# A change to a kernel

A Trainium2 kernel in raw Bass. Each change is traced through the code before it is run; then its result is given, and at the end why.

## The inputs

From the reference program:

~~~python
D_MODEL = 1024
BATCH = 1
SEQ = 1024
DEPTH = 2
DEC_BATCH = 8
DEC_SEQ = 1
PAST_LEN = 1024
PAGE_SIZE = 128
S5_WIDTH = D_MODEL // 2
S5_GROUP = 16
S5_GROUPS = S5_WIDTH // S5_GROUP
S5_STATE = 64
MLSTM_WIDTH = D_MODEL - S5_WIDTH
MLSTM_HEAD_DIM = 128
MLSTM_HEADS = MLSTM_WIDTH // MLSTM_HEAD_DIM
MLSTM_CHUNK = 64
ATT_HEAD_DIM = 128
ATT_HEADS = D_MODEL // ATT_HEAD_DIM
ATT_KV_HEADS = 2
ATT_GROUP = ATT_HEADS // ATT_KV_HEADS
ATT_WIDTH = ATT_HEADS * ATT_HEAD_DIM
IDX_HEADS = 8
IDX_DIM = 64
TOPK_MAX = 256
Q_BLOCK = 128
D_FF = 4 * D_MODEL
EPS = 1e-6
IN0_SIZES = (S5_WIDTH, MLSTM_WIDTH, MLSTM_WIDTH, MLSTM_WIDTH, MLSTM_WIDTH, MLSTM_HEADS, MLSTM_HEADS)
IN1_SIZES = (ATT_WIDTH, ATT_KV_HEADS * ATT_HEAD_DIM, ATT_KV_HEADS * ATT_HEAD_DIM, IDX_HEADS * IDX_DIM, IDX_DIM, IDX_HEADS)
IN0_WIDTH = sum(IN0_SIZES)
IN1_WIDTH = sum(IN1_SIZES)
kernel_name = "hybrid_s5_mlstm_dsa_decoder_step"
~~~

The reference program's inputs, by name, type and shape:

~~~text
x_prompt: float32 [1, 1024, 1024]
x_sample: float32 [8, 1, 1024]
state_s5_re: float32 [8, 32, 64]
state_s5_im: float32 [8, 32, 64]
state_mlstm_c: float32 [8, 4, 128, 128]
state_mlstm_n: float32 [8, 4, 128]
state_mlstm_m: float32 [8, 4]
cache_k: float32 [80, 128, 2, 128]
cache_v: float32 [80, 128, 2, 128]
cache_kidx: float32 [80, 128, 64]
page_table: int32 [8, 8]
norm_mix: float32 [2, 1024]
norm_mlp: float32 [2, 1024]
norm_final: float32 [1024]
w_in0: float32 [1024, 2568]
s5_lam_re: float32 [32, 64]
s5_lam_im: float32 [32, 64]
s5_log_dt: float32 [32]
s5_b_re: float32 [32, 64, 16]
s5_b_im: float32 [32, 64, 16]
s5_c_re: float32 [32, 16, 64]
s5_c_im: float32 [32, 16, 64]
s5_d: float32 [512]
w_glu: float32 [512, 512]
b_glu: float32 [512]
b_igate: float32 [4]
b_fgate: float32 [4]
w_out0: float32 [1024, 1024]
w_in1: float32 [1024, 2120]
w_out1: float32 [1024, 1024]
w_up: float32 [2, 1024, 4096]
w_down: float32 [2, 4096, 1024]
~~~

## The kernel

This version passes the check below. Parts that the changes do not touch are left out, as marked.

~~~python
import math
from contextlib import ExitStack
import concourse.bass as bass
import concourse.mybir as mybir
F32 = mybir.dt.float32
F32R = mybir.dt.float32r
I32 = mybir.dt.int32
ALU = mybir.AluOpType
ACT = mybir.ActivationFunctionType
AX_X = mybir.AxisListType.X
P = 128
D = 1024
KT = D // P
T = 1024
B = 8
N = T + B
CHUNKS = 3
CH = N // CHUNKS
TB = T // P
FF_GROUPS = 4
EPS = 1e-6
# ... lines 22 to 48 left out
        self.sem = ctx.enter_context(nc.semaphore(name))
        self.base = 0
    def at(self, n):
        return n + self.base
    def passed(self, n):
        self.base += n
class Tiles:
    pass
class Machine:
    def __init__(self, ctx, nc, ins, outs):
        self.nc, self.ctx = nc, ctx
        self.ins, self.outs = ins, outs
        def sb(name, shape, dt=F32):
            return ctx.enter_context(nc.sbuf_tensor(name, shape, dt))
        self.left, self.mixed, self.ahead, self.right = ExitStack(), ExitStack(), ExitStack(), ExitStack()
        self.layer = 0
        self.resid = sb("resid", [P, KT, N])
        self.inv_rms = sb("inv_rms", [P, N])
        self.mark = sb("mark", [P, 4])
        self.ident = sb("ident", [P, P])
        self.ones = sb("ones", [P, P])
        self.w_hi = sb("w_hi", [P, 2, KT, P])
        self.w_lo = sb("w_lo", [P, 2, KT, P])
        self.w_raw = sb("w_raw", [P, 2, KT, P])
        self.raw = [self.w_raw[:, slot] for slot in range(2)]
        self.vec_rows = sb("vec_rows", [48, P])
        self.vecs = sb("vecs", [P, 48])
        self.g_mix = [self.vecs[:, 0:8], self.vecs[:, 8:16]]
# ... lines 77 to 82 stand in the diff
            return Signal(ctx, nc, name)
        self.w_loaded0 = signal("w_loaded0")
        self.w_loaded1 = signal("w_loaded1")
        self.unit_done = signal("unit_done")
        self.set_free = signal("set_free")
        self.consts_set = signal("consts_set")
        self.norm_g = signal("norm_g")
        self.w_split = signal("w_split")
        self.lo_ready = signal("lo_ready")
        self.sq_used = signal("sq_used")
        self.mean_part = signal("mean_part")
        self.sq_done = signal("sq_done")
        self.ssq_done = signal("ssq_done")
        self.mean_set = signal("mean_set")
        self.inv_done = signal("inv_done")
# ... lines 98 to 101 left out
        self.evac_a = signal("evac_a")
        self.evac_b = signal("evac_b")
        self.pe_a = signal("pe_a")
        self.pe_b = signal("pe_b")
        self.pe_c = signal("pe_c")
        self.pe_d = signal("pe_d")
        self.pe_e = signal("pe_e")
        self.act_a = signal("act_a")
# ... lines 110 to 112 left out
        self.dve_a = signal("dve_a")
        self.dve_b = signal("dve_b")
# ... lines 115 to 142 left out
    def tile(self, stack, name, shape, side="left"):
        return stack.enter_context(self.nc.sbuf_tensor(f"{name}{self.layer}", shape, F32, side=side))
def place_wide(m, name="proj", rows=20):
    m.proj = m.tile(m.right, name, [P, rows, N], side="right")
def place_in(m, layer):
    m.left.close()
    m.right.close()
    m.layer = layer
    m.last_width = 36 if layer == 0 else IDIM + IH
    if layer == 0:
        m.gates = m.tile(m.right, "gates", [36, 1, N], side="right")
        m.x_hi = m.tile(m.left, "in_x_hi", [P, KT, N])
        m.x_lo = m.tile(m.left, "in_x_lo", [P, KT, N])
# ... lines 156 to 162 stand in the diff
    m.last_lo = m.tile(m.left, "in_last_lo", [P, KT, m.last_width])
    if layer == 0:
        m.last_raw = m.tile(m.left, "in_last_raw", [P, KT, m.last_width])
        m.ring = [m.tile(m.left, f"in_ring{slot}_", [P, N]) for slot in range(2)]
# ... lines 167 to 180 left out
def place_out(m):
# ... lines 182 to 186 left out
    m.x_hi = m.tile(m.left, "out_x_hi", [P, KT, N])
    m.x_lo = m.tile(m.left, "out_x_lo", [P, KT, N])
    m.relu = m.sq = [m.tile(m.left, f"relu_{slot}_", [P, N])[:] for slot in range(2)]
def place_mlp(m):
    m.h_hi, m.h_lo = m.x_hi, m.x_lo
    m.x_hi, m.x_lo = m.next_hi, m.next_lo
def token_cols(n):
    return slice(n * CH, (n + 1) * CH)
def phase_load_x(m):
    nc = m.nc
    place_wide(m, "x_rows")
# ... lines 198 to 217 stand in the diff
            nc.gpsimd.memset(m.ident[:], 0.0)
            nc.gpsimd.memset(m.ones[:], 1.0)
            nc.gpsimd.memset(m.eps[:], EPS)
# ... lines 221 to 236 stand in the diff
                last.then_inc(m.pe_a.sem, 1)
            pe.wait_ge(m.dma_c.sem, m.dma_c.at(16))
            for k in range(KT):
# ... lines 240 to 251 stand in the diff
                               ("norm_final", 40, 8)):
                src = m.ins[name]
                src = src.rearrange("l (k p) -> (l k) p", p=P) if len(src.shape) == 2 else src.rearrange("(k p) -> k p", p=P)
                act.dma_start(m.vec_rows[r:r + n, :], src).then_inc(m.norm_g.sem, 16)
            def squares(n, x, t):
                act.drain()
                return nc.scalar.activation(sq[0:n], x, ACT.Square, accum_out=ssq[0:n, t:t + 1])
            act.wait_ge(m.dve_b.sem, m.dve_b.at(1))
# ... lines 260 to 274 stand in the diff
            V.memset(m.inv_rms[:, 0:1], 0.0).then_inc(m.set_free.sem, 2)
            V.memset(m.inv_rms[:, 1:2], 0.0).then_inc(m.unit_done.sem, 2)
            V.memset(m.inv_rms[:, 2:3], 0.0).then_inc(m.w_split.sem, 2)
# ... lines 278 to 308 stand in the diff
    sp.wait_ge(m.w_split.sem, m.w_split.at(2 * j + slot - 1))
    sp.dma_start(m.raw[slot], src).then_inc(w_loaded.sem, 16)
# ... lines 311 to 314 left out
def split_unit(pool, m, slot, j):
    w_loaded = m.w_loaded1 if slot else m.w_loaded0
    pool.wait_ge(w_loaded.sem, w_loaded.at(16 * j + 16))
    pool.wait_ge(m.unit_done.sem, m.unit_done.at(2 * j + slot - 1))
    split(pool, m, m.raw[slot], m.w_hi[:, slot], m.w_lo[:, slot]).then_inc(m.w_split.sem, 1)
def split(pool, m, x, hi, lo):
    one = m.ones[:, 0:x.shape[2]].unsqueeze(1).to_broadcast(list(x.shape))
    m.nc.gpsimd.tensor_tensor(parts(hi), x, one, ALU.mult)
    pool.drain()
    return m.nc.gpsimd.tensor_tensor(parts(lo), x, hi, ALU.subtract)
# ... lines 325 to 330 left out
def unit_matmuls(pe, m, slot, j, x_hi, x_lo, ready=None):
    banks = [m.ps[3 * slot + c][:, 0:CH] for c in range(CHUNKS)]
    pe.wait_ge(m.w_split.sem, m.w_split.at(2 * j + slot + 1))
    pe.wait_ge(m.set_free.sem, m.set_free.at(2 * j + slot + 1))
    for k in range(KT):
        if ready:
            ready(k)
        last = product_parts(m.nc, banks, m.w_hi[:, slot, k, :], m.w_lo[:, slot, k, :], x_hi[:, k], x_lo[:, k],
                             k == 0, k == KT - 1)
    last.then_inc(m.unit_done.sem, 1)
# ... lines 341 to 345 left out
def scaled_tile(act, m, x_hi, gain, k):
    return m.nc.scalar.mul(parts(x_hi[:, k, :]), m.resid[:, k, :], gain[:, k:k + 1]).then_inc(m.tiles_ready.sem, 1)
def low_tile(dve, m, x_hi, x_lo, gain, k, before=0):
# ... lines 349 to 351 left out
def square_tile(act, m, k, before=0):
    if k >= 3:
        act.wait_ge(m.sq_used.sem, m.sq_used.at(before * (KT - 1) + k - 2))
    m.nc.scalar.activation(m.sq[k % 2] if k else m.inv_rms[:], m.resid[:, k, :], ACT.Square).then_inc(m.sq_done.sem, 1)
def add_square(dve, m, k, before=0):
    dve.wait_ge(m.sq_done.sem, m.sq_done.at(before * KT + k + 1))
    if k:
        dve.drain()
        m.nc.vector.tensor_tensor(m.inv_rms[:], m.inv_rms[:], m.sq[k % 2], ALU.add).then_inc(m.sq_used.sem, 1)
def norm_ready(pe, m):
    def ready(k):
# ... lines 363 to 365 left out
def last_tile_act(act, m, gain):
    scaled_tile(act, m, m.x_hi, gain, KT - 1)
    square_tile(act, m, KT - 1)
    act.wait_ge(m.mean_set.sem, m.mean_set.at(1))
    m.nc.scalar.activation(m.inv_rms[:], m.inv_rms[:], ACT.Sqrt).then_inc(m.inv_done.sem, 1)
def last_tile_dve(dve, m, gain):
    low_tile(dve, m, m.x_hi, m.x_lo, gain, KT - 1)
    add_square(dve, m, KT - 1)
    for c in range(CHUNKS):
        dve.wait_ge(m.ssq_done.sem, m.ssq_done.at(c + 1))
        ins = m.nc.vector.tensor_scalar(m.inv_rms[:, token_cols(c)], m.ps[6 + c % 2][:, 0:CH], 1.0 / D, EPS, ALU.mult, ALU.add)
        if c == 0:
            ins.then_inc(m.mean_part.sem, 1)
    dve.drain()
    m.nc.vector.reciprocal(m.inv_rms[:], m.inv_rms[:]).then_inc(m.mean_set.sem, 1)
    dve.wait_ge(m.inv_done.sem, m.inv_done.at(1))
def first_units(pe, m):
    nc = m.nc
    tile_ready = norm_ready(pe, m)
    def ready(k):
        if k == KT - 2:
            pe.wait_ge(m.sq_used.sem, m.sq_used.at(KT - 1))
            for c in range(CHUNKS):
                if c == 2:
                    pe.wait_ge(m.mean_part.sem, m.mean_part.at(1))
                nc.tensor.matmul(m.ps[6 + c % 2][:, 0:CH], m.ones[:], m.inv_rms[:, token_cols(c)], start=True, stop=True
                                 ).then_inc(m.ssq_done.sem, 1)
        tile_ready(k)
    unit_matmuls(pe, m, 0, 0, m.x_hi, m.x_lo, ready=ready)
# ... lines 395 to 407 left out
        self.at = 0
    def take(self, *shape, parts=P):
        n = math.prod(shape)
        ap = self.flat[0:parts, self.at:self.at + n]
        self.at += n
        assert self.at <= self.flat.shape[1], self.at
        names = "abcd"[:len(shape)]
        spec = " ".join(names)
        return ap if len(shape) == 1 else ap.rearrange(f"p ({spec}) -> p {spec}", **dict(zip(names[1:], shape[1:])))
# ... lines 417 to 425 left out
    at = a.at
# ... lines 427 to 464 left out
    at = {}
# ... lines 466 to 473 left out
    for b, slot in enumerate(((11, 6), (12, 1), (12, 6), (13, 3), (15, 5), (16, 0), (16, 4), (17, 1))):
        put(*slot, "swap_in", b)
    for b, slot in enumerate(((12, 3), (13, 0), (13, 5), (14, 0), (16, 2), (16, 7), (17, 4), (17, 7))):
        put(*slot, "swap_out", b)
    for i, slot in enumerate(((14, 4), (14, 6), (15, 0), (15, 1), (15, 2), (17, 2), (17, 5), (17, 6), (18, 1), (18, 4),
                              (18, 6))):
# ... lines 480 to 483 left out
    order = [("lam", 0), ("s0", 0)]
    for slot in sorted(at):
        order += at[slot]
    return at, order, {task: n for n, task in enumerate(order)}
def phase_in0(m):
    nc = m.nc
    w_in = m.ins["w_in0"].rearrange("(k p) n -> p k n", p=P)
# ... lines 491 to 494 left out
    units = 20
# ... lines 496 to 498 left out
    C1 = 6.28125
    C2 = TWO_PI - C1
# ... lines 501 to 506 stand in the diff
        eng.wait_ge(m.side_done.sem, m.side_done.at(side_no[task] + 1))
    def free(*task):
# ... lines 509 to 517 left out
    with nc.Block() as block:
        @block.gpsimd
        def _(pool):
# ... lines 521 to 527 left out
            pool.drain()
            nc.gpsimd.affine_select(out=s.swap, in_=s.swap, compare_op=ALU.not_equal, fill=1.0, base=GS,
                                    pattern=[[-1, P]], channel_multiplier=1)
# ... lines 531 to 537 stand in the diff
                split_unit(pool, m, u % 2, u // 2)
                if u == 13:
                    both_freed(pool, "m1", len(tri) - 1)
# ... lines 541 to 544 left out
        def _(sp):
            def load(u):
                load_unit(sp, m, u % 2, u // 2, w_in[:, :, u * P:u * P + P])
            def store(u):
                if u < 16:
                    sp.wait_ge(m.set_free.sem, m.set_free.at(u + 3))
                else:
                    sp.wait_ge(m.o_gated.sem, m.o_gated.at(u - 15))
                dst = m.s5_dram[u * P:(u + 1) * P] if u < 4 else m.ml_dram[:, u - 4]
                sp.dma_start(dst, m.ring[u % 2][:]).then_inc(m.ring_out[u % 2].sem, 16)
            for half in (top, bot):
                sp.dma_start(s.lam_rows[:, 0, half], m.ins["s5_lam_re"]).then_inc(m.dma_a.sem, 16)
                sp.dma_start(s.lam_rows[:, 1, half], m.ins["s5_lam_im"]).then_inc(m.dma_a.sem, 16)
            sp.dma_start(s.dt, m.ins["s5_log_dt"].partition_broadcast(P)).then_inc(m.dma_a.sem, 16)
            for part, name in enumerate(("re", "im")):
                for half in (top, bot):
                    sp.dma_start(s.c_rows[:, part, :, half], m.ins["s5_c_" + name].rearrange("(t g) c s -> (g c) t s", t=4)
                                 ).then_inc(m.dma_b.sem, 16)
            for at, name in enumerate(("re", "im", "re")):
# ... lines 564 to 569 left out
            sp.dma_start(m.spill, m.resid[:]).then_inc(m.x_stored.sem, 16)
            sp.wait_ge(m.pool_a.sem, m.pool_a.at(1))
            with nc.allow_non_contiguous_dma("16 bytes a row"):
                sp.dma_start(wg[:, :, 0:4], w_in[:, :, 2560:2564]).then_inc(m.dma_d.sem, 16)
                sp.dma_start(wg[:, :, 32:36], w_in[:, :, 2564:2568]).then_inc(m.dma_d.sem, 16)
            load(2)
            load(3)
            for u in range(units):
                store(u)
                if u + 4 < units:
                    load(u + 4)
            for slot in range(2):
                load_unit(sp, m, slot, units // 2, w_out[:, :, slot * P:slot * P + P])
            for slot in range(2):
                sp.wait_ge(m.ring_out[slot].sem, m.ring_out[slot].at(16 * units // 2))
        @block.tensor
# ... lines 586 to 592 stand in the diff
                pe.wait_ge(m.dma_a.sem, m.dma_a.at(80))
                for part in range(2):
                    last = nc.tensor.transpose(bank("lam", 0)[:, G * part:G * part + G], s.lam_rows[:, part, :],
                                               m.ident[0:G, 0:G])
# ... lines 597 to 653 left out
            def final(_):
# ... lines 655 to 657 left out
                nc.tensor.transpose(out[0:G, 0:P], s.bp[:, :, NC], m.ident[:])
                for a in range(2):
                    last = nc.tensor.transpose(out[:, P + P * a:2 * P + P * a],
                                               s.sv[:, 4 * a:4 * a + 4, :].rearrange("p b g -> p (b g)"), m.ident[:])
# ... lines 662 to 668 stand in the diff
                def beside(step, u=u):
                    for kind, i in side_at.get((u, step), ()):
                        kinds[kind](i)
                unit_matmuls(pe, m, u % 2, u // 2, m.x_hi, m.x_lo, ready=beside)
            pe.wait_ge(m.pool_a.sem, m.pool_a.at(2))
            pe.wait_ge(m.set_free.sem, m.set_free.at(units + 1))
            for step in range(KT):
                last = product_parts(nc, [m.ps[chunk][0:36, 0:CH] for chunk in range(CHUNKS)], m.last_hi[:, step],
                                     m.last_lo[:, step], m.x_hi[:, step], m.x_lo[:, step], step == 0, step == KT - 1)
            last.then_inc(m.pe_a.sem, 1)
        @block.scalar
# ... lines 680 to 685 stand in the diff
            nc.scalar.activation(s.tmp[:, 0, :], s.tmp[:, 0, :], ACT.Exp).then_inc(m.act_b.sem, 1)
            act.wait_ge(m.dve_c.sem, m.dve_c.at(1))
# ... lines 688 to 699 left out
            def et(i):
                done(act, "et", i)
                nc.scalar.copy(s.et[:, quad(i)].rearrange("p g n -> p (g n)"), bank("et", i)).then_inc(free("et", i), 1)
# ... lines 703 to 735 left out
            def final(_):
# ... lines 737 to 739 left out
                nc.scalar.copy(fin[:, P:3 * P], out[:, P:3 * P]).then_inc(m.fin_set.sem, 1)
# ... lines 741 to 747 left out
            def gate(u):
                act.wait_ge(m.set_free.sem, m.set_free.at(u + 3))
                nc.scalar.activation(m.ring[u % 2][:], m.ring[u % 2][:], ACT.Sigmoid).then_inc(m.o_gated.sem, 1)
# ... lines 751 to 759 left out
            act.wait_ge(m.y_out.sem, m.y_out.at(16 * 2 * (SC + 1)))
            act.wait_ge(m.stored.sem, m.stored.at(64))
# ... lines 762 to 769 stand in the diff
                    dve.wait_ge(m.ring_out[u % 2].sem, m.ring_out[u % 2].at(16 * (u // 2)))
                out = m.ring[u % 2]
                for c in range(CHUNKS):
                    src, r, dst = m.ps[3 * (u % 2) + c][:, 0:CH], m.inv_rms[:, token_cols(c)], out[:, token_cols(c)]
# ... lines 774 to 1076 left out
    for slot, q in enumerate(m.side_free):
        q.passed(len([n for n in range(len(side_order) - 1) if n % 2 == slot]))
    for q in m.ring_out:
# ... lines 1080 to 1085 stand in the diff
    place_mixer(m)
    w_glu = m.wts[:].rearrange("p a b c -> p (a b c)").rearrange("p (k n) -> p k n", k=4)
    y = m.normed[:, 4:8, :]
    u = m.hidden[:, 0:4, :]
    x = Carver(m.resid[:])
    inner = x.take(4, N)
    gated = x.take(4, N)
    with nc.Block() as block:
        @block.sync
        def _(sp):
            for k in range(4):
                load = (m.dma_c, m.dma_d, m.dma_e, m.dma_f)[k]
                sp.dma_start(y[:, k], m.y_dram[k * P:(k + 1) * P]).then_inc(load.sem, 16)
                sp.dma_start(u[:, k], m.s5_dram[k * P:(k + 1) * P]).then_inc(load.sem, 16)
# ... lines 1100 to 1104 left out
        def _(dve):
            V = nc.vector
            for k in range(4):
                load = (m.dma_c, m.dma_d, m.dma_e, m.dma_f)[k]
                dve.wait_ge(load.sem, load.at(32))
# ... lines 1110 to 1152 left out
    for load in (m.dma_c, m.dma_d, m.dma_e, m.dma_f):
# ... lines 1154 to 1292 left out
def phase_ml_chunks(m):
# ... lines 1294 to 1299 left out
    with nc.Block() as block:
        @block.sync
        def _(sp):
            def stage(c, slot, first):
                if not first:
                    sp.wait_ge(m.dve_e.sem, m.dve_e.at(c - 1))
                load = m.dma_b if slot else m.dma_a
                sp.dma_start(s.stage[slot], m.ml_dram[:, :, bass.ds(c * MC, MC)]).then_inc(load.sem, 16)
# ... lines 1308 to 1318 left out
        def _(pe):
            def scores(c, slot, first):
                load = m.dma_b if slot else m.dma_a
                pe.wait_ge(load.sem, load.at((c - slot) * 8 + 16))
# ... lines 1323 to 1335 left out
            def combine(c, slot, first):
# ... lines 1337 to 1347 left out
                last.then_inc(m.pe_b.sem, 1)
            def turn(c):
# ... lines 1350 to 1352 left out
                last.then_inc(m.pe_c.sem, 1)
# ... lines 1354 to 1367 left out
            nc.tensor.transpose(ps_a[0:MH, 0:P], s.c_state[:, :, DH], m.ident[:]).then_inc(m.pe_d.sem, 1)
        @block.scalar
        def _(act):
            def chunk(c, first):
# ... lines 1372 to 1379 left out
                if not first:
                    act.wait_ge(m.pe_b.sem, m.pe_b.at(c))
# ... lines 1382 to 1387 left out
                act.wait_ge(m.pe_b.sem, m.pe_b.at(c + 1))
# ... lines 1389 to 1397 left out
            nc.scalar.copy(s.n_rows[0:MH, 0], ps_a[0:MH, 0:P]).then_inc(m.act_d.sem, 1)
# ... lines 1399 to 1407 left out
        def _(dve):
            V = nc.vector
            def chunk(c, slot, first):
                dve.wait_ge(m.pe_a.sem, m.pe_a.at(c + 1))
                dve.wait_ge(m.pool_a.sem, m.pool_a.at(c + 1))
                if not first:
                    dve.wait_ge(m.pe_b.sem, m.pe_b.at(c))
# ... lines 1415 to 1434 left out
                if not first:
                    dve.wait_ge(m.pe_c.sem, m.pe_c.at(c))
                V.tensor_tensor(s.h_tok, s.num[:, :, 0:DH], s.den[:, 0].unsqueeze(2).to_broadcast([P, MH, DH]),
                                ALU.mult).then_inc(m.dve_c.sem, 1)
                dve.wait_ge(m.pe_c.sem, m.pe_c.at(c + 1))
# ... lines 1440 to 1456 left out
def phase_ml_samples(m):
# ... lines 1458 to 1467 left out
    with nc.Block() as block:
        @block.sync
        def _(sp):
            sp.dma_start(s.n_rows[0:B * MH, 0], m.ins["state_mlstm_n"].rearrange("b h k -> (b h) k")).then_inc(m.dma_c.sem, 16)
            def load(b, slot, first):
                if not first:
                    sp.wait_ge(m.act_a.sem, m.act_a.at(b - 1))
                sem = m.dma_b if slot else m.dma_a
                sp.dma_start(c_old[slot], m.ins["state_mlstm_c"][bass.ds(b, 1)].rearrange("b h k v -> k (b h) v")
                             ).then_inc(sem.sem, 16)
# ... lines 1478 to 1518 left out
        def _(act):
# ... lines 1520 to 1534 left out
            act.wait_ge(m.pe_b.sem, m.pe_b.at(1))
            nc.scalar.copy(s.n_rows[0:B * MH, 1], m.ps[2][0:B * MH, 0:P]).then_inc(m.act_b.sem, 1)
        @block.vector
        def _(dve):
# ... lines 1539 to 1549 left out
            dve.wait_ge(m.pe_b.sem, m.pe_b.at(1))
# ... lines 1551 to 1558 left out
            def alone(b, slot):
                V.tensor_scalar(v_one[slot], v_tok, m.ident[0:B, bass.ds(b, 1)], None, ALU.mult).then_inc(m.dve_a.sem, 1)
            def update(b, slot, last_pair):
                dve.wait_ge(m.pe_c.sem, m.pe_c.at(b + 1))
# ... lines 1563 to 1593 left out
def phase_out(m, w_name, layer):
# ... lines 1595 to 1599 left out
    x_hi, x_lo = m.x_hi, m.x_lo
    with nc.Block() as block:
        @block.sync
        def _(sp):
            sp.dma_start(m.resid[:, 0:KT // 2], m.spill[:, 0:KT // 2]).then_inc(m.x_back.sem, 16)
            sp.dma_start(m.resid[:, KT // 2:], m.spill[:, KT // 2:]).then_inc(m.dma_a.sem, 16)
# ... lines 1606 to 1621 left out
        def _(act):
            for k in range(KT):
                nc.scalar.copy(parts(x_hi[:, k]), m.normed[:, k]).then_inc(m.tiles_ready.sem, 1)
# ... lines 1625 to 1653 left out
        last = nc.vector.tensor_tensor(x, m.ps[3 * slot + c][:, 0:CH], x, ALU.add)
    last.then_inc(m.set_free.sem, 1)
def phase_mlp(m, layer):
# ... lines 1657 to 1659 left out
    w_in = m.ins["w_in1"].rearrange("(k p) n -> p k n", p=P)
    per_group = 2 * KT
    units = FF_GROUPS * per_group
# ... lines 1663 to 1665 left out
    with nc.Block() as block:
# ... lines 1667 to 1717 left out
        def _(act):
            last_tile_act(act, m, m.g_mlp[layer])
            with act.Fori(0, FF_GROUPS * KT // 2) as i:
                for slot in range(2):
# ... lines 1722 to 1726 left out
                    nc.scalar.copy(parts(x), m.relu[slot]).then_inc(m.act_a.sem, 1)
# ... lines 1728 to 1783 left out
def phase_final(m):
# ... lines 1785 to 1789 left out
    sums, root = st[:, 0], st[:, 1]
# ... lines 1791 to 1796 left out
    with nc.Block() as block:
# ... lines 1798 to 1808 left out
        def _(pe):
# ... lines 1810 to 1825 left out
            last.then_inc(m.ssq_done.sem, 1)
# ... lines 1827 to 1829 left out
        def _(act):
            square_tile(act, m, KT - 1)
            nc.scalar.mul(m.resid[:, KT - 1, :], m.resid[:, KT - 1, :], m.g_final[:, KT - 1:KT]).then_inc(m.act_a.sem, 1)
            act.wait_ge(m.mean_set.sem, m.mean_set.at(1))
            nc.scalar.activation(root, root, ACT.Sqrt).then_inc(m.inv_done.sem, 1)
            act.wait_ge(m.inv_done.sem, m.inv_done.at(1))
            for t in range(n_out):
                act.wait_ge(m.pe_a.sem, m.pe_a.at(t + 1))
                nc.scalar.mul(y[0:rows(t), t, 0:512], halves(t)[0], root[0:rows(t), t:t + 1]).then_inc(m.act_b.sem, 1)
        @block.vector
        def _(dve):
# ... lines 1841 to 1844 left out
            dve.wait_ge(m.ssq_done.sem, m.ssq_done.at(1))
# ... lines 1846 to 1848 left out
            V.reciprocal(root, sums).then_inc(m.mean_set.sem, 1)
            dve.wait_ge(m.inv_done.sem, m.inv_done.at(1))
# ... lines 1851 to 1863 left out
Q_UNITS, KV_UNITS, QI_UNITS = 8, 4, 4
def score_width(i):
    return P * (i + 1)
def l1_tiles(m):
# ... lines 1868 to 1877 left out
    x = Carver(m.small[:])
# ... lines 1879 to 1882 left out
    s.table = x.take(B * PAGES, parts=1).bitcast(I32)
    s.q_s = x.take(B, AH)
    s.cand = x.take(TB)
# ... lines 1886 to 1891 stand in the diff
    s.need = x.take(TB)
    s.limit = x.take(TB)
# ... lines 1894 to 1897 left out
    s.same = x.take(B, PAGES, parts=SB)
    s.before = x.take(B, PAGES, parts=SB)
# ... lines 1900 to 1916 left out
def phase_in1(m):
    nc = m.nc
    w_in = m.ins["w_in1"].rearrange("(k p) n -> p k n", p=P)
    units = QI_UNITS
    M = IDIM + IH
    place_in(m, 1)
    with nc.Block() as block:
        @block.gpsimd
        def _(pool):
            split_unit(pool, m, 1, 0)
            pool.wait_ge(m.dma_a.sem, m.dma_a.at(16))
            split(pool, m, m.last_raw, m.last_hi[:], m.last_lo[:]).then_inc(m.pool_a.sem, 1)
# ... lines 1929 to 1931 left out
        def _(sp):
            sp.dma_start(m.last_raw, w_in[:, :, IN1_QI + units * P:IN1_QI + units * P + M]).then_inc(m.dma_a.sem, 16)
            for u in range(2, units):
                load_unit(sp, m, u % 2, u // 2, w_in[:, :, IN1_QI + u * P:IN1_QI + u * P + P])
            sp.dma_start(m.spill, m.resid[:]).then_inc(m.x_stored.sem, 16)
# ... lines 1937 to 1940 left out
        def _(pe):
# ... lines 1942 to 1945 left out
            pe.wait_ge(m.set_free.sem, m.set_free.at(units + 1))
# ... lines 1947 to 1972 left out
def phase_rows(m):
# ... lines 1974 to 1978 left out
    half = TB // 2
    with nc.Block() as block:
# ... lines 1981 to 2006 left out
        @block.gpsimd
        def _(pool):
# ... lines 2009 to 2014 stand in the diff
                nc.gpsimd.affine_select(out=s.score[i], in_=s.score[i], compare_op=ALU.is_ge, fill=NEG, base=P * i,
                                        pattern=[[-1, score_width(i)]], channel_multiplier=1)
            nc.gpsimd.affine_select(out=s.last_row, in_=s.last_row, compare_op=ALU.is_equal, fill=0.0, base=1 - PAGES,
                                    pattern=[[-PAGES, B]], channel_multiplier=1)
            nc.gpsimd.affine_select(out=s.same, in_=s.same, compare_op=ALU.is_ge, fill=0.0, base=0,
                                    pattern=[[-PAGES, B], [0, PAGES]], channel_multiplier=1)
            pool.drain()
            nc.gpsimd.affine_select(out=s.same, in_=s.same, compare_op=ALU.is_ge, fill=0.0, base=PAGES - 1,
# ... lines 2023 to 2037 left out
def phase_index(m):
# ... lines 2039 to 2046 left out
    with nc.Block() as block:
        @block.sync
        def _(sp):
            for b in range(B):
                if b >= 4:
                    sp.wait_ge(m.pe_c.sem, m.pe_c.at(b - 3))
# ... lines 2053 to 2057 left out
        def _(pe):
# ... lines 2059 to 2069 left out
            def weights_and_new():
                pe.wait_ge(m.dve_b.sem, m.dve_b.at(1))
                nc.tensor.matmul(turned[:, 0:SB], m.ones[0:IH, :], s.w_row.rearrange("p b h -> p (b h)"), start=True, stop=True)
                nc.tensor.matmul(turned[:, SB:2 * SB], m.ones[0:IDIM, :], s.qk_new.rearrange("p b h -> p (b h)"),
                                 start=True, stop=True).then_inc(m.pe_b.sem, 1)
            def turn_keys(b):
# ... lines 2076 to 2083 left out
                last.then_inc(m.pe_c.sem, 1)
# ... lines 2085 to 2100 left out
            nc.tensor.transpose(turned[0:SB, 0:PAGE], s.tok_score.rearrange("p b j -> p (b j)"), m.ident[:]
                                ).then_inc(m.pe_b.sem, 1)
# ... lines 2103 to 2114 left out
        def _(dve):
# ... lines 2116 to 2119 left out
            V.tensor_tensor(by_h(s.qk_new), by_h(s.qi_s[0:IDIM, :, 0]),
                            x[0:IDIM, KI, T:N].unsqueeze(1).to_broadcast([IDIM, IH, B]), ALU.mult).then_inc(m.dve_b.sem, 1)
            def weights_and_new():
                dve.wait_ge(m.pe_b.sem, m.pe_b.at(1))
# ... lines 2124 to 2138 left out
            def keep_keys(b):
                dve.wait_ge(m.pe_c.sem, m.pe_c.at(b + 1))
# ... lines 2141 to 2143 left out
            for n, (i, h) in enumerate(steps):
# ... lines 2145 to 2149 left out
                else:
                    ins = V.scalar_tensor_tensor(s.score[i], rect[n % 2][:, 0:w], s.w_tok[:, i, h:h + 1], s.score[i],
# ... lines 2152 to 2165 left out
            dve.wait_ge(m.pe_b.sem, m.pe_b.at(2))
            V.tensor_copy(s.page_score[:, 0:PAGE], turned[0:SB, 0:PAGE])
        @block.gpsimd
        def _(pool):
            for i in range(2, TB):
                pool.wait_ge(m.dve_a.sem, m.dve_a.at(IH * (i - 1)))
                diag = s.score[i][:, i * P:(i + 1) * P]
# ... lines 2173 to 2184 left out
def phase_topk(m):
# ... lines 2186 to 2200 left out
    x_hi, x_lo = m.x_hi, m.x_lo
# ... lines 2202 to 2208 left out
    w_in = m.ins["w_in1"].rearrange("(k p) n -> p k n", p=P)
    w_out = m.ins["w_out1"].rearrange("(k p) n -> p k n", p=P)
    units = Q_UNITS + KV_UNITS
# ... lines 2212 to 2220 left out
        at = 3 * (u % 2) if u < Q_UNITS else 0
# ... lines 2222 to 2227 left out
    with nc.Block() as block:
        @block.sync
        def _(sp):
            def load(u):
                load_unit(sp, m, u % 2, u // 2, w_in[:, :, u * P:u * P + P])
            def store(u):
                sp.wait_ge(m.set_free.sem, m.set_free.at(u + 3))
                sp.dma_start(m.q_dram[:, u], m.proj[:, u % 2]).then_inc(m.ring_out[u % 2].sem, 16)
            def load_keys(b):
                for j in range(PAGES):
                    page = sp.value_load(s.table[0:1, b * PAGES + j:b * PAGES + j + 1], min_val=0, max_val=n_pages - 1)
                    if j == 0 and b >= 2:
                        sp.wait_ge(m.pe_b.sem, m.pe_b.at(KVH * (b - 1)))
# ... lines 2241 to 2255 left out
            sp.wait_ge(m.unit_done.sem, m.unit_done.at(units))
# ... lines 2257 to 2267 left out
        def _(pe):
            def unit_step(n):
                u, k = n // KT, n % KT
                if k == 0:
                    pe.wait_ge(m.w_split.sem, m.w_split.at(u + 1))
# ... lines 2273 to 2277 left out
            def turn_keys(t):
# ... lines 2279 to 2288 left out
                last.then_inc(m.pe_b.sem, 1)
            def key_logits(t):
# ... lines 2291 to 2296 left out
                last.then_inc(m.pe_c.sem, 1)
            def rows(t):
                n = P if t < TB else B
                cols = slice(t * P, t * P + n)
                if t == 0:
                    pe.wait_ge(m.set_free.sem, m.set_free.at(units + 2))
# ... lines 2303 to 2320 left out
            t = BITS - first_turn
            n = unit_steps(BITS - 1).stop
# ... lines 2323 to 2340 stand in the diff
            while t < 2 * B - 1:
                t += 1
                next_keys()
            key_logits(2 * B - 1)
            pe.wait_ge(m.dve_d.sem, m.dve_d.at(1))
            nc.tensor.matmul(news[:, 0:SB], m.ones[:], s.new_logit.rearrange("p b h -> p (b h)"), start=True, stop=True
# ... lines 2347 to 2350 left out
        def _(act):
            def copy_keys(t):
                act.wait_ge(m.pe_b.sem, m.pe_b.at(t + 1))
                if t >= 2:
                    act.wait_ge(m.pe_c.sem, m.pe_c.at(t - 1))
# ... lines 2356 to 2376 left out
        def _(dve):
# ... lines 2378 to 2428 left out
            for step in range(BITS):
                k = BITS - 1 - step
                for mark, (i, x, n) in zip(marks, sets):
# ... lines 2432 to 2439 stand in the diff
                dve.wait_ge(m.act_a.sem, m.act_a.at(step + 1))
                V.tensor_tensor(s.keep[:, 1:TB], s.cnt[:, 1:TB], s.after[:, 1:TB], ALU.is_le)
# ... lines 2442 to 2444 left out
                ins = V.scalar_tensor_tensor(s.cand.bitcast(I32), s.keep, k, s.base, ALU.logical_shift_left, ALU.bitwise_or)
# ... lines 2446 to 2463 left out
            for i in by_act:
                V.tensor_tensor(s.tau[:, i:i + 1], s.cand[:, i:i + 1], s.after[:, i:i + 1], ALU.add)
# ... lines 2466 to 2468 left out
            for i, x, n in sets[1:3] + sets[0:1] + sets[3:]:
                w = x.shape[1]
# ... lines 2471 to 2477 stand in the diff
                        ins = V.tensor_tensor(s.new_logit[:, :, g * AG:(g + 1) * AG], s.q_s[:, :, g * AG:(g + 1) * AG],
                                              m.proj[:, KT1 + g, T:N].unsqueeze(2).to_broadcast([P, B, AG]), ALU.mult)
# ... lines 2480 to 2507 left out
            dve.wait_ge(m.pe_c.sem, m.pe_c.at(2 * B))
# ... lines 2509 to 2527 left out
def phase_attend(m):
# ... lines 2529 to 2544 left out
    with nc.Block() as block:
# ... lines 2546 to 2549 left out
        def _(pe):
# ... lines 2551 to 2564 left out
            def turn_probs(n):
# ... lines 2566 to 2574 left out
                last.then_inc(m.pe_b.sem, 1)
            def values(n):
# ... lines 2577 to 2585 left out
                last.then_inc(m.pe_c.sem, 1)
            def turn(n):
# ... lines 2588 to 2590 left out
                nc.tensor.transpose(ps_ot[:, 0:P], o_tok[n % 2], m.ident[:]).then_inc(m.pe_d.sem, 1)
# ... lines 2592 to 2603 left out
        def _(dve):
            V = nc.vector
            def mask(n):
# ... lines 2607 to 2610 left out
                if n >= 2:
                    dve.wait_ge(m.pe_b.sem, m.pe_b.at(n - 1))
# ... lines 2613 to 2616 left out
            def copy_t(n):
                i, h = heads[n]
                half = dve_blocks(i)
                dve.wait_ge(m.pe_b.sem, m.pe_b.at(n + 1))
                if n >= 2:
                    dve.wait_ge(m.pe_c.sem, m.pe_c.at(n - 1))
# ... lines 2623 to 2625 left out
            def norm(n):
                a = 4 * (n % 4)
                dve.wait_ge(m.pe_c.sem, m.pe_c.at(n + 1))
# ... lines 2629 to 2643 left out
        def _(act):
# ... lines 2645 to 2651 left out
            def copy_t(n):
                i, h = heads[n]
                half = dve_blocks(i)
                act.wait_ge(m.pe_b.sem, m.pe_b.at(n + 1))
                if n >= 2:
                    act.wait_ge(m.pe_c.sem, m.pe_c.at(n - 1))
                nc.scalar.copy(probs_t[n % 2][:, half:i + 1].rearrange("p a n -> p (a n)"), by_act[:, 0:(i + 1 - half) * P]
                               ).then_inc(m.act_b.sem, 1)
            def out(n):
                i, h = heads[n]
                act.wait_ge(m.pe_d.sem, m.pe_d.at(n + 1))
                nc.scalar.copy(m.normed[:, h, i * P:(i + 1) * P], ps_ot[:, 0:P]).then_inc(m.act_c.sem, 1)
# ... lines 2664 to 2677 left out
def phase_attend_samples(m):
# ... lines 2679 to 2686 left out
    small, o_bank = m.ps[0], m.ps[2]
# ... lines 2688 to 2695 left out
    with nc.Block() as block:
# ... lines 2697 to 2701 left out
        def _(dve):
# ... lines 2703 to 2707 left out
            V.tensor_scalar(s.top_d, m.ident[0:BH, 0:BH], s.top_t[:, 0:1], None, ALU.mult).then_inc(m.dve_a.sem, 1)
# ... lines 2709 to 2720 left out
            V.tensor_tensor(by_j, by_j, flat3(s.total).unsqueeze(1).to_broadcast([P, PAGES, BH]), ALU.mult).then_inc(m.dve_c.sem, 1)
# ... lines 2722 to 2728 left out
            dve.wait_ge(m.pe_b.sem, m.pe_b.at(B))
# ... lines 2730 to 2740 left out
        def _(pe):
            pe.wait_ge(m.dve_a.sem, m.dve_a.at(1))
            nc.tensor.transpose(small[0:BH, 0:P], flat3(s.top), m.ident[:]).then_inc(m.pe_a.sem, 1)
            pe.wait_ge(m.dve_a.sem, m.dve_a.at(2))
            nc.tensor.matmul(small[:, P:P + BH], m.ones[0:BH, :], s.top_d, start=True, stop=True).then_inc(m.pe_a.sem, 1)
            pe.wait_ge(m.dve_a.sem, m.dve_a.at(3))
            nc.tensor.matmul(small[:, P + BH:P + 2 * BH], m.ones[:], flat3(s.total), start=True, stop=True).then_inc(m.pe_a.sem, 1)
            pe.wait_ge(m.dve_c.sem, m.dve_c.at(1))
            for b in range(B):
# ... lines 2750 to 2755 left out
                last.then_inc(m.pe_b.sem, 1)
# ... lines 2757 to 2790 left out
def kernel(**inputs):
# ... lines 2792 to 2797 left out
    for name in _INS:
        a = _np.ascontiguousarray(inputs[name])
        arrays[f"in_{name}"] = a
        ins[name] = nc.dram_tensor(f"in_{name}", a.shape, _mybir.dt.from_np(a.dtype), kind="ExternalInput").ap()
# ... lines 2802 to 2806 left out
~~~

## The check

Each version is built for the chip and then run in the instruction-level simulator with its race detector on. The run must end, and the outputs must be finite and agree with the reference within bounds. A version can fail by a data race, a semaphore race, a deadlock, NaN or inf, wrong values, a read of memory that it has not written, or a refusal by the build. The simulator fills memory that was never written with NaN and refuses most reads of bytes that still belong to an earlier tile. The race detector takes semaphore waits and drains, with what follows from them, as order. Queue order serves between TensorE's matmuls and transposes, except in the row-tile case below; on another engine it does not order a compute instruction's write after an earlier compute instruction's read, whatever the distance. It also counts as data races, when nothing orders them, two engines on one PSUM bank and 32-partition quadrant, reads included; two matmuls from different row tiles of one tiling mode into one bank and quadrant; and two Pool instructions in which different Q7 cores both read or both write the same 16 partitions, the cores being counted from each operand's start partition. A wait on an engine's compute instruction covers its earlier compute instructions. Most reads of SBUF or PSUM bytes last written under another tensor's name are refused, padding included.

## Change 1, to the kernel above

~~~diff
--- before.py
+++ after.py
@@ -77,6 +77,7 @@
         self.g_mlp = [self.vecs[:, 16:24], self.vecs[:, 24:32]]
         self.s5_d, self.b_glu, self.g_final = self.vecs[:, 32:36], self.vecs[:, 36:40], self.vecs[:, 40:48]
         self.eps = sb("eps", [P, 1])
+        self.row_stat = sb("row_stat", [P, 2, TB + 1])
         self.ps_pair = [ctx.enter_context(nc.psum_tensor(f"ps{b}", [P, 1024], F32)) for b in range(4)]
         self.ps = [self.ps_pair[b // 2][:, (b % 2) * 512:(b % 2) * 512 + 512] for b in range(8)]
         def signal(name):
@@ -156,7 +157,7 @@
     else:
         place_wide(m, rows=IN1_ROWS)
         m.score = m.tile(m.right, "score", [P, 1, P * TB * (TB + 1) // 2], side="right")
-        m.small = m.tile(m.right, "small", [P, 1, 2100], side="right")
+        m.small = m.tile(m.right, "small", [P, 1, 2140], side="right")
         m.keys = m.tile(m.right, "keys", [P, 1, 6144], side="right")
         m.x_hi, m.x_lo = m.next_hi, m.next_lo
     m.last_hi = m.tile(m.left, "in_last_hi", [P, KT, m.last_width])
@@ -198,20 +199,17 @@
     x_tok = m.proj[:, 0:KT, 0:T]
     x_smp = m.proj[0:B, 8, 0:D]
     sq = m.proj[:, 9, 0:D]
-    diag = m.proj[:, 10, 0:T].rearrange("p (t n) -> p t n", t=TB)
-    diag_s = m.proj[0:B, 11, 0:B]
-    ssq = m.proj[:, 12, 0:TB + 1]
-    root = m.proj[:, 13, 0:TB + 1]
+    ssq = m.row_stat[:, 0]
     w_in = m.ins["w_in0"].rearrange("(k p) n -> p k n", p=P)
-    one = m.ones[:].unsqueeze(1).to_broadcast([P, KT, P])
     with nc.Block() as block:
         @block.sync
         def _(sp):
             src = m.ins["x_prompt"].rearrange("b (t p) f -> p (b t) f", p=P)
             for t in range(TB):
+                if t == TB - 2:
+                    sp.dma_start(m.raw[0], w_in[:, :, 0:P]).then_inc(m.w_loaded0.sem, 16)
                 sp.dma_start(x_tok[:, t, :], src[:, t, :]).then_inc(m.page_in[t].sem, 16)
             sp.dma_start(x_smp, m.ins["x_sample"].rearrange("b o f -> (b o) f")).then_inc(m.dma_c.sem, 16)
-            sp.dma_start(m.raw[0], w_in[:, :, 0:P]).then_inc(m.w_loaded0.sem, 16)
             sp.dma_start(m.raw[1], w_in[:, :, P:2 * P]).then_inc(m.w_loaded1.sem, 16)
         @block.gpsimd
         def _(pool):
@@ -221,16 +219,14 @@
             pool.drain()
             nc.gpsimd.affine_select(out=m.ident[:], in_=m.ident[:], compare_op=ALU.not_equal, fill=1.0,
                                     base=0, pattern=[[-1, P]], channel_multiplier=1).then_inc(m.consts_set.sem, 1)
-            for slot, w_loaded in enumerate((m.w_loaded0, m.w_loaded1)):
-                pool.wait_ge(w_loaded.sem, w_loaded.at(16))
-                split(pool, m, m.raw[slot], m.w_hi[:, slot], m.w_lo[:, slot]).then_inc(m.w_split.sem, 1)
+            pool.wait_ge(m.w_loaded0.sem, m.w_loaded0.at(16))
+            split(pool, m, m.raw[0], m.w_hi[:, 0], m.w_lo[:, 0]).then_inc(m.w_split.sem, 1)
         @block.tensor
         def _(pe):
             pe.wait_ge(m.consts_set.sem, m.consts_set.at(1))
             for t in range(TB):
                 pe.wait_ge(m.page_in[t].sem, m.page_in[t].at(16))
                 if t >= 3:
-                    pe.wait_ge(m.evac_a.sem, m.evac_a.at(t - 2))
                     pe.wait_ge(m.evac_b.sem, m.evac_b.at(t - 2))
                 for k in range(KT):
                     last = nc.tensor.transpose(m.ps_pair[t % 3][:, k * P:(k + 1) * P], x_tok[:, t, k * P:(k + 1) * P], m.ident[:])
@@ -240,12 +236,6 @@
                 last = nc.tensor.transpose(m.ps[6][:, k * B:(k + 1) * B], x_smp[:, k * P:(k + 1) * P], m.ident[0:B, 0:B])
             pe.wait_ge(m.norm_g.sem, m.norm_g.at(80))
             nc.tensor.transpose(m.ps[7][:, 0:48], m.vec_rows[:], m.ident[0:48, 0:48]).then_inc(m.pe_b.sem, 1)
-            pe.wait_ge(m.dve_a.sem, m.dve_a.at(1))
-            pe.wait_ge(m.evac_a.sem, m.evac_a.at(TB))
-            pe.wait_ge(m.evac_b.sem, m.evac_b.at(TB))
-            for t in range(TB):
-                nc.tensor.matmul(m.ps[t // 4][:, (t % 4) * P:(t % 4 + 1) * P], m.ones[:], diag[:, t], start=True, stop=True)
-            nc.tensor.matmul(m.ps[2][:, 0:B], m.ones[0:B, :], diag_s, start=True, stop=True).then_inc(m.pe_c.sem, 1)
         @block.scalar
         def _(act):
             for name, r, n in (("norm_mix", 0, 16), ("norm_mlp", 16, 16), ("s5_d", 32, 4), ("b_glu", 36, 4),
@@ -260,15 +250,8 @@
             for t in range(TB):
                 act.wait_ge(m.page_in[t].sem, m.page_in[t].at(16))
                 squares(P, x_tok[:, t, :], t)
-                act.wait_ge(m.pe_a.sem, m.pe_a.at(t + 1))
-                nc.scalar.copy(m.resid[:, 0:4, t * P:(t + 1) * P], m.ps[2 * (t % 3)][:].rearrange("p (k n) -> p k n", k=4)
-                               ).then_inc(m.evac_a.sem, 1)
             act.wait_ge(m.dma_c.sem, m.dma_c.at(16))
-            squares(B, x_smp, TB).then_inc(m.act_a.sem, 1)
-            act.wait_ge(m.mean_set.sem, m.mean_set.at(1))
-            nc.scalar.activation(root, root, ACT.Sqrt).then_inc(m.inv_done.sem, 1)
-            act.wait_ge(m.pe_c.sem, m.pe_c.at(1))
-            nc.scalar.copy(m.inv_rms[:, 0:512], m.ps[0][:])
+            squares(B, x_smp, TB)
         @block.vector
         def _(dve):
             V = nc.vector
@@ -278,31 +261,22 @@
             V.memset(ssq, 1.0).then_inc(m.dve_b.sem, 1)
             for t in range(TB):
                 dve.wait_ge(m.pe_a.sem, m.pe_a.at(t + 1))
-                V.tensor_copy(m.resid[:, 4:8, t * P:(t + 1) * P], m.ps[2 * (t % 3) + 1][:].rearrange("p (k n) -> p k n", k=4)
-                              ).then_inc(m.evac_b.sem, 1)
-            dve.wait_ge(m.act_a.sem, m.act_a.at(1))
-            V.tensor_scalar(root, ssq, 1.0 / D, EPS, ALU.mult, ALU.add)
-            V.drain()
-            V.reciprocal(root, root).then_inc(m.mean_set.sem, 1)
+                for half in range(2):
+                    last = V.tensor_copy(m.resid[:, 4 * half:4 * half + 4, t * P:(t + 1) * P],
+                                         m.ps[2 * (t % 3) + half][:].rearrange("p (k n) -> p k n", k=4))
+                last.then_inc(m.evac_b.sem, 1)
             dve.wait_ge(m.pe_b.sem, m.pe_b.at(1))
             V.tensor_copy(m.resid[:, :, T:N], m.ps[6][:, 0:KT * B].rearrange("p (k n) -> p k n", k=KT))
             V.tensor_copy(m.vecs[:], m.ps[7][:, 0:48])
-            dve.wait_ge(m.inv_done.sem, m.inv_done.at(1))
-            V.tensor_tensor(diag, m.ident[:].unsqueeze(1).to_broadcast([P, TB, P]),
-                            root[:, 0:TB].unsqueeze(2).to_broadcast([P, TB, P]), ALU.mult)
-            V.tensor_scalar(diag_s, m.ident[0:B, 0:B], root[0:B, TB:TB + 1], None, ALU.mult).then_inc(m.dve_a.sem, 1)
-            dve.wait_ge(m.pe_c.sem, m.pe_c.at(1))
-            V.tensor_copy(m.inv_rms[:, 512:T], m.ps[1][:])
-            V.tensor_copy(m.inv_rms[:, T:N], m.ps[2][:, 0:B])
     m.unit_done.passed(2)
     m.w_split.passed(2)
     m.norm_g.passed(80)
     m.dma_c.passed(16)
     for q in m.page_in:
         q.passed(16)
-    for q in (m.consts_set, m.pe_b, m.pe_c, m.act_a, m.mean_set, m.inv_done, m.dve_a, m.dve_b):
+    for q in (m.consts_set, m.pe_b, m.dve_b):
         q.passed(1)
-    for q in (m.pe_a, m.evac_a, m.evac_b):
+    for q in (m.pe_a, m.evac_b):
         q.passed(TB)
 def load_unit(sp, m, slot, j, src):
     w_loaded = m.w_loaded1 if slot else m.w_loaded0
@@ -501,6 +475,9 @@
     rnd = 12582912.0
     top, bot = slice(0, GS), slice(GS, P)
     fin = s.spare[:, 0:3 * P]
+    ssq, root = m.row_stat[:, 0], m.row_stat[:, 1]
+    diag = m.ring[1][:, 0:T].rearrange("p (t n) -> p t n", t=TB)
+    diag_s = m.ring[1][0:B, T:N]
     def bank(*task):
         return m.ps[6 + side_no[task] % 2]
     def done(eng, *task):
@@ -531,7 +508,7 @@
             pool.drain()
             nc.gpsimd.affine_select(out=s.swap, in_=s.swap, compare_op=ALU.not_equal, fill=1.0, base=-GS,
                                     pattern=[[-1, P]], channel_multiplier=1).then_inc(m.pool_b.sem, 1)
-            for u in range(2, units + 1):
+            for u in range(1, units + 1):
                 if u == 2:
                     pool.wait_ge(m.dma_d.sem, m.dma_d.at(32))
                     split(pool, m, wg, m.last_hi[:], m.last_lo[:]).then_inc(m.pool_a.sem, 1)
@@ -586,7 +563,9 @@
         def _(pe):
             def begin(*task):
                 n = side_no[task]
-                if n >= 2:
+                if n < 2:
+                    pe.wait_ge(m.evac_a.sem, m.evac_a.at(2))
+                else:
                     freed(pe, n - 2)
             def lam():
                 begin("lam", 0)
@@ -662,7 +641,15 @@
                 last.then_inc(m.side_done.sem, 1)
             kinds = {"c": c, "et": et, "k": k, "m1": m1, "swap_in": swap_in, "swap_out": swap_out, "y": y, "fin": final}
             unit_matmuls(pe, m, 0, 0, m.x_hi, m.x_lo, ready=norm_ready(pe, m))
-            unit_matmuls(pe, m, 1, 0, m.x_hi, m.x_lo)
+            pe.wait_ge(m.ssq_done.sem, m.ssq_done.at(1))
+            for t in range(TB):
+                last = nc.tensor.matmul(m.ps[6 + t // 4][:, (t % 4) * P:(t % 4 + 1) * P], m.ones[:], diag[:, t], start=True, stop=True)
+            last.then_inc(m.mean_part.sem, 1)
+            def sample_roots(k):
+                if k == 3:
+                    pe.wait_ge(m.evac_a.sem, m.evac_a.at(1))
+                    nc.tensor.matmul(m.ps[6][:, 0:B], m.ones[0:B, :], diag_s, start=True, stop=True).then_inc(m.mean_part.sem, 1)
+            unit_matmuls(pe, m, 1, 0, m.x_hi, m.x_lo, ready=sample_roots)
             lam()
             s0()
             for u in range(2, units):
@@ -680,6 +667,8 @@
         def _(act):
             for k in range(KT):
                 scaled_tile(act, m, m.x_hi, m.g_mix[0], k)
+            act.wait_ge(m.mean_set.sem, m.mean_set.at(1))
+            nc.scalar.activation(root, root, ACT.Sqrt).then_inc(m.inv_done.sem, 1)
             act.wait_ge(m.dma_a.sem, m.dma_a.at(80))
             nc.scalar.activation(s.dt, s.dt, ACT.Exp).then_inc(m.act_a.sem, 1)
             act.wait_ge(m.dve_b.sem, m.dve_b.at(1))
@@ -762,8 +751,21 @@
         @block.vector
         def _(dve):
             V = nc.vector
+            V.tensor_scalar(root, ssq, 1.0 / D, EPS, ALU.mult, ALU.add)
+            V.drain()
+            V.reciprocal(root, root).then_inc(m.mean_set.sem, 1)
             for k in range(KT):
                 low_tile(dve, m, m.x_hi, m.x_lo, m.g_mix[0], k)
+            dve.wait_ge(m.inv_done.sem, m.inv_done.at(1))
+            V.tensor_tensor(diag, m.ident[:].unsqueeze(1).to_broadcast([P, TB, P]),
+                            root[:, 0:TB].unsqueeze(2).to_broadcast([P, TB, P]), ALU.mult)
+            V.tensor_scalar(diag_s, m.ident[0:B, 0:B], root[0:B, TB:TB + 1], None, ALU.mult).then_inc(m.ssq_done.sem, 1)
+            dve.wait_ge(m.mean_part.sem, m.mean_part.at(1))
+            V.tensor_copy(m.inv_rms[:, 0:512], m.ps[6][:])
+            V.tensor_copy(m.inv_rms[:, 512:T], m.ps[7][:]).then_inc(m.evac_a.sem, 1)
+            dve.wait_ge(m.mean_part.sem, m.mean_part.at(2))
+            V.tensor_copy(m.inv_rms[:, T:N], m.ps[6][:, 0:B]).then_inc(m.evac_a.sem, 1)
+            V.drain()
             def evac(u):
                 dve.wait_ge(m.unit_done.sem, m.unit_done.at(u + 1))
                 if u >= 2:
@@ -1080,6 +1082,10 @@
         q.passed(16 * units // 2)
     m.tiles_ready.passed(KT)
     m.lo_ready.passed(KT)
+    m.evac_a.passed(2)
+    m.mean_part.passed(2)
+    for q in (m.mean_set, m.inv_done, m.ssq_done):
+        q.passed(1)
     units_passed(m, units)
 def phase_s5_glu(m):
     nc = m.nc
@@ -1886,6 +1892,7 @@
     s.cnt = x.take(TB)
     s.base = x.take(TB).bitcast(I32)
     s.keep = x.take(TB).bitcast(I32)
+    s.next_bit = x.take(32).bitcast(I32)
     s.sign = x.take(TB)
     s.after = x.take(TB)
     s.tau = x.take(TB)
@@ -2009,6 +2016,8 @@
             for i in range(2):
                 nc.gpsimd.memset(s.score[i], 0.0)
             nc.gpsimd.memset(s.last_row, 1.0)
+            for k in range(30):
+                nc.gpsimd.memset(s.next_bit[:, k:k + 1], (3 << k) >> 1)
             nc.gpsimd.memset(s.same, 1.0)
             pool.drain()
             for i in range(2):
@@ -2323,18 +2332,18 @@
             def next_keys():
                 key_logits(t - 1)
                 turn_keys(t)
-            next_keys()
             for n in range(n, KT * (units - 1)):
                 unit_step(n)
+            next_keys()
             pe.wait_ge(m.dve_b.sem, m.dve_b.at(BITS + 2))
             nc.tensor.matmul(counts[0:SB, 0:1], group, s.cnt[0:SB, 0:1], start=True, stop=True)
             nc.tensor.matmul(counts[0:SB, 1:2], s.before.rearrange("p b j -> p (b j)"), s.cnt[0:SB, 1:2],
                              start=True, stop=True).then_inc(m.pe_a.sem, 1)
             for k in range(KT):
-                if k % 2 == 0:
-                    t += 1
-                    next_keys()
                 unit_step(KT * (units - 1) + k)
+            for _ in range(2):
+                t += 1
+                next_keys()
             pe.wait_ge(m.dve_e.sem, m.dve_e.at(1))
             nc.tensor.transpose(news[:, SB:2 * SB], s.page_score[:, 0:PAGE], m.ident[0:SB, 0:SB])
             nc.tensor.matmul(news[:, 2 * SB:2 * SB + B], m.ones[0:SB, :], s.last_val, start=True, stop=True)
@@ -2432,8 +2441,7 @@
                     if i not in by_act:
                         count(i, mark, x, n)
                 if step >= 1:
-                    clear, bit = ~(1 << k), (1 << (k - 1) if k else 0)
-                    V.tensor_scalar(s.base, s.cand.bitcast(I32), clear, bit, ALU.bitwise_and, ALU.bitwise_or)
+                    V.tensor_tensor(s.base, s.cand.bitcast(I32), s.next_bit[:, k:k + 1].to_broadcast([P, TB]), ALU.bitwise_xor)
                 if step in ended:
                     evict(ended[step])
                 V.drain()
@@ -2471,7 +2479,7 @@
                 if i == 0:
                     for u in range(max(ended.values()) + 1, units - 1):
                         evict(u)
-                if i == 5:
+                if i == 6:
                     evict(units - 1)
                     V.drain()
                     for g in range(KVH):
~~~

### Trace

**Step 1, the diff in order.**
- Constructor: adds SBUF `row_stat` [128, 2, 9], 72 bytes a partition.
- `place_in`: `small` grows from 2100 to 2140 words, 160 bytes.
- `phase_load_x`: `ssq` moves to `row_stat[:, 0]`. The root, diag and broadcast steps go, with the traffic on `evac_a`, `act_a`, `mean_set`, `inv_done`, `pe_c` and `dve_a`. VectorE evacuates both halves. Only unit 0 is split. The `raw[0]` DMA moves earlier.
- `phase_in0`: Pool also splits unit 1. The root is computed here, diag sits in `ring[1]`, and broadcasts go through banks 6 and 7 under `ssq_done`, `mean_part` and `evac_a`. Bases are advanced at the end.
- `l1_tiles` and `phase_rows`: `next_bit`, 32 words, 30 columns set by Pool.
- `phase_topk`: key work moves after unit steps, an xor replaces and/or, and the last evict moves from `i == 5` to `i == 6`.

**Step 2, evacuation in `phase_load_x`.** For t=0 PE fills banks 0 and 1 and increments `pe_a`. VectorE waits `at(1)`, copies half 0 from bank 0 and half 1 from bank 1, and the second copy increments `evac_b`. At t=3 PE reuses pair 0 after `evac_b.at(1)`. At t=7 it reuses pair 1 after `evac_b.at(5)`, which stands for t=4. The wait on the second copy covers the first. ScalarE no longer touches these banks, so dropping `evac_a` leaves no reader uncovered.

**Step 3, who writes `ssq`.** `V.memset(ssq, 1.0)` writes all 128×9 values and increments `dve_b`; ScalarE waits `dve_b.at(1)` before `squares`. Column 8 gets only partitions 0 to 7, the rest hold 1.0. The last `squares(B, x_smp, TB)` increments nothing. Does VectorE's first read in `phase_in0` race with it? The only thing between them is the end of the `nc.Block()`. The printed code already depends on that boundary: VectorE's `resid` and `vecs` copies carry no increment, and ScalarE's `scaled_tile` reads both at once in the next block. The boundary closes this.

**Step 4, counts for weights.** VectorE's memset puts `w_split` at 2 and Pool's unit 0 makes 3; the base becomes 2. In `phase_in0` unit 1 waits `w_loaded1.at(16)`, supplied by the DMA of the earlier block, and `unit_done.at(0)`, which is 2 and already there. Its split makes `w_split` 4. PE waits `at(1)`=3 for unit 0 and `at(2)`=4 for unit 1. `load(2)` waits 3. `load(3)` waits 4, so `raw[1]` is not overwritten before its split. At u=2 Pool waits `dma_d` 32; its DMAs are issued before `load(2)`, after `pool_a.at(1)`. The writer of that first `pool_a` is in a left-out line, before the loop or not at all, since the loop's own split is the second count that PE waits for.

**Step 5, removed increments.** `pe_c`, `act_a`, `mean_set`, `inv_done` and `dve_a` lose one increment and one `passed(1)` each; `evac_a` loses eight and `passed(TB)`. At the end of `phase_in0`, `evac_a` and `mean_part` pass 2, and `mean_set`, `inv_done` and `ssq_done` pass 1. That equals two VectorE copies, two PE increments and one of each other. Later absolute waits such as `mean_part.at(1)` become 3, beyond old values.

**Step 6, the root chain.** VectorE writes `root`, drains, takes the reciprocal, and increments `mean_set`. ScalarE, after eight `scaled_tile` calls that wait on nothing shown, waits 1, takes Sqrt in place, and increments `inv_done`. VectorE meanwhile does eight `low_tile` calls, fed by ScalarE, then waits `inv_done`. There is no cycle, and the in-place chain is ordered at every link.

**Step 7, diag in `ring[1]`.** Columns 0 to 1023 are all written, and partitions 0 to 7 of columns 1024 to 1031 hold `diag_s`, so each matmul operand is written under the ring's own name. Could unit 1's result overwrite it too early? `evac(1)` waits `unit_done.at(2)`, incremented after both reads in PE's queue, and `V.drain()` separates the two VectorE writers. `evac(0)` uses `ring[0]`.

**Step 8, banks 6 and 7.** t=0..3 fill bank 6, t=4..7 fill bank 7. Each product is `start=True` over its own 128 columns and nothing accumulates across them, so the cleared bits the PSUM page describes do no harm. `mean_part`=1 releases VectorE's two 512-column copies, then `evac_a`=1. PE at k=3 waits for that before writing `ps[6][:, 0:8]`; VectorE waits `mean_part` 2, copies, and makes `evac_a` 2. The K=8 matmul against the earlier K=128 ones is thus ordered by a semaphore. Unit 1 itself uses banks 3 to 5. `lam` (n=0) and `s0` (n=1) go through `begin`, waiting `evac_a.at(2)`; later tasks follow `freed`.

**Step 9, can this stall?** PE's k=3 needs unit 1's split, the DMA, and `evac_a` 1. VectorE's copies need only PE's unit 0 and diag group. VectorE reaches `evac(0)` after k=3 of unit 1, which needs no eviction, as `set_free` starts at 2. The chain advances. `V.drain()` precedes the first use of `inv_rms` by VectorE. Readers in left-out lines cannot be inspected.

**Step 10, the xor.** The old form clears bit k and sets bit k-1. The mask `(3 << k) >> 1` is 1 at k=0, 3 at k=1, 805306368 at k=29. Xor agrees if `cand` has bit k set and k-1 clear. `cand = keep<<k | base`: after one step `base` has k-1 set and nothing lower, and `keep`, 0 or 1, restores k only. At k=0, xor with 1 clears bit 0. The starting value and BITS are left out; 30 columns serve BITS up to 31. The sign bit is untouched either way. VectorE's raw-bit mode does exact xor, per the Trainium skill's DVE operand page. Masks with two adjacent bits survive even an fp32 constant. Pool writes them in an earlier block, and no printed line overwrites them.

**Step 11, key order.** The first `next_keys()` now follows unit 10, then two follow unit 11 instead of four inside it. The `while t < 2 * B - 1` loop makes up the rest, so each t from its start to 15 occurs once. Units 10 and 11 now run before key turns they formerly followed. Would their loads wait for those turns? `load_keys(b)` waits `pe_b`, and its place beside `load(10)` and `load(11)` on the sync queue is in left-out lines, so no cycle is shown.

**Step 12, `i == 6`.** Evicting unit 11 later delays `dve_d`. PE needs unit 11's values only after `dve_d.at(1)`, and `rows` waits `set_free.at(units + 2)`. VectorE's wait is for `unit_done`, reached by PE before `dve_e`. A later `dve_d` covers no fewer of VectorE's earlier instructions.

**Step 13, weighing.** Space growth is 232 bytes and the total cannot be formed. No printed line yields a fault. The riskiest new access is diag in `ring[1]` with banks 6 and 7 shared with `lam` and `s0`; `unit_done.at(2)` and `evac_a.at(2)` close it. Residual doubt lies in the sync queue's order in `phase_topk` and in the unseen start of the bit search. The forecast is a pass.

Verdict before the run: it passes the check (chance of passing: 82 in 100).

### Result

The version passed the check.

## Why change 1 passed

A near version failed with a data race:

~~~text
RaceCondition: Single-core race (core 0)
WRITE(w_raw) without proper synchronization with prior op WRITE(w_raw) that updates w_loaded1 to 16, but this WRITE only waited on w_loaded1 >= 0. Both are SDMA packets (numbered per (queue, engine) ring, over the whole run, in the order their producers registered them): prior is packets on HWDGE queue of SP (qSPDynamicHW) engines 0,1,2,3,4,5,6,7,8,9,10,11,12,13,14,15 (#10 on engine 0); current is packets on HWDGE queue of SP (qSPDynamicHW) engines 0,1,2,3,4,5,6,7,8,9,10,11,12,13,14,15 (#11 on engine 0): same ring (engine 0), but no packet from #10 up to (not including) #11 carries DMB or WB,  [cut]
[cut]
~~~

From that version to this one:

~~~diff
--- before.py
+++ after.py
@@ -530,5 +530,4 @@
                 dst = m.s5_dram[u * P:(u + 1) * P] if u < 4 else m.ml_dram[:, u - 4]
                 sp.dma_start(dst, m.ring[u % 2][:]).then_inc(m.ring_out[u % 2].sem, 16)
-            load(1)
             for half in (top, bot):
                 sp.dma_start(s.lam_rows[:, 0, half], m.ins["s5_lam_re"]).then_inc(m.dma_a.sem, 16)
~~~

The version holds because each load into `raw[1]` is ordered after the previous one has landed and been read. `phase_load_x` issues the first with `w_loaded1` +16, and nothing in that phase waits for it any more; only Pool's `for u in range(1, units + 1)` does later. The next write is `load(3)`, whose wait is `w_split.at(2)`, or 4 with the base of 2. Pool brings `w_split` to 4 only after `w_loaded1.at(16)` and its split of unit 1.

The near version also had `load(1)` in `phase_in0`. Its wait is `w_split.at(0)`, which is 2 and already met, so a second DMA wrote `raw[1]` while the first could still be in flight. The message names two SP writes of `w_raw`, the prior one raising `w_loaded1` to 16 and the later one having waited only for 0. Both were on one ring, and the DMA page says that the same queue or engine does not order a DMA after an earlier DMA's write; the completion semaphore does. Dropping `load(1)` leaves a single load of unit 1.

The block boundary between the phases did not cover that DMA, as the message shows. It suffices for the engine writes of `row_stat`, as the pass shows.

On a chip. No chip run of this version is shown, and a pass in the simulator leaves that open.

The trace in hindsight. The forecast was right. Step 4 decided it: `load(3)` waits for 4 and Pool reaches 4 only after `w_loaded1.at(16)`, so the single preload is ordered before the next write; in the near version `load(1)` came between them with no such wait. Step 13 ranked the diag tile in `ring[1]` and the shared banks as riskiest, though the near failure was at `raw[1]`. Step 3's conclusion holds, but its example is false of the kernel before the change: there the `resid` and `vecs` copies came before the VectorE instruction that raised `dve_a`, PE waited for that and raised `pe_c`, and ScalarE waited for `pe_c`, so semaphores ordered them. One access that did rest on the block boundary there was SP's DMA of `resid` to `spill` in `phase_in0`, before which SP waited on nothing. Step 12's claim about when PE needs unit 11's values rests on left-out lines, as do parts of steps 9, 10 and 11, and step 4's first `pool_a`. The pass settles, for the simulator, the doubts over the sync queue's order in `phase_topk`, the start of the bit search and the unseen readers of `inv_rms`.

To carry over. When a preload stays in one phase and its consumer moves to the next, list every DMA into that buffer and check that each later one waits on something that implies the earlier one's completion semaphore; a wait already met by a carried-over base, or a shared queue, does not order them.
